# A change to a kernel

A Trainium2 kernel in raw Bass. Each change is traced through the code before it is run; then its result is given, and at the end why.

## The inputs

From the reference program:

~~~python
D_MODEL = 1024
BATCH = 1
SEQ = 256
DEPTH = 2
CTX_LEN = 256
GRID_W = 64
F_GROUPS = 4
F_GROUP_DIM = D_MODEL // 16
F_WIDTH = F_GROUPS * F_GROUP_DIM
G_HEADS = 4
G_HEAD_DIM = D_MODEL // 16
G_WIDTH = G_HEADS * G_HEAD_DIM
CHUNK = 128
A_HEADS = 8
A_NOPE = D_MODEL // 16
A_ROPE = D_MODEL // 32
A_V = D_MODEL // 16
A_QK = A_NOPE + A_ROPE
A_WIDTH = A_HEADS * A_V
Q_LORA = D_MODEL // 4
KV_LORA = D_MODEL // 8
MIX_WIDTH = F_WIDTH + G_WIDTH + A_WIDTH
IN_WIDTH = 2 * F_WIDTH + 3 * G_WIDTH + Q_LORA + KV_LORA + A_ROPE + A_WIDTH
ROPE_BASE = 10000.0
EPS = 1e-6
Q_BLOCK = 128
DEPTH_2 = 1
HEAD_DIM = 64
N_HEADS = 8
DILATED_GROUPS = ((128, 1), (512, 4), (2048, 16))
N_GROUPS = len(DILATED_GROUPS)
ATTN_WIDTH = N_HEADS * HEAD_DIM
CONV_CHANNELS = 512
CONV_WIDTH = 31
D_FF = -(-8 * D_MODEL // (3 * 256)) * 256
ROPE_THETA = 10000.0
BLOCK = 128
LN_EPS = 1e-5
QKV_COLS = N_GROUPS * 3 * ATTN_WIDTH
IN_COLS = QKV_COLS + 2 * CONV_CHANNELS + 2 * D_MODEL
def setup_inputs(seed=0):
    out = dict(first_inputs(seed))
    for name, value in second_inputs(seed + 1).items():
        if name != "x":
            out[name + "_2"] = value
    return out
def setup_inputs(seed=0):
    import zlib
    import numpy as np
    out = dict(_drawn_inputs(seed))
    spreads = {}
    factors = {'ctx': 5.461,
     'b_mod': 5.493,
     'norm_g': 7.166,
     'g_ln_g': 8.0,
     'g_bs': 8.0,
     'q_a_g': 8.0,
     'w_uq': 2.822,
     'kv_a_g': 8.0,
     'q_norm_g': 8.0,
     'k_norm_g': 8.0,
     'conv_b_2': 200.0,
     'conv_ln_g_2': 130.523,
     'conv_ln_b_2': 200.0,
     'ln1_b_2': 2.76,
     'ln2_b_2': 2.884,
     'conv_w_2': 4.691,
     'w_conv_out_2': 3.876}
    for name, (base, spread) in spreads.items():
        noise = np.random.default_rng([zlib.crc32(name.encode()), seed]).standard_normal(out[name].shape)
        drawn = base * np.exp(spread * noise) if base else spread * noise
        out[name] = __import__('jax').numpy.asarray(drawn.astype(out[name].dtype))
    for name, factor in factors.items():
        out[name] = (out[name] * factor).astype(out[name].dtype)
    return out
~~~

## The kernel

This version passes the check below. Parts that the changes do not touch are left out, as marked.

~~~python
import math
from contextlib import ExitStack
import numpy as np
import concourse.bass as bass
from concourse import mybir
F32 = mybir.dt.float32
F32R = mybir.dt.float32r
I32 = mybir.dt.int32
ALU = mybir.AluOpType
ACT = mybir.ActivationFunctionType
AX = mybir.AxisListType
P = 128
# ... lines 13 to 15 left out
KD = D // P
# ... lines 17 to 22 left out
NHL = 5
# ... lines 24 to 26 left out
def const_layout():
    items = [
        ("cvec", 8 * 2), ("bmod", 2 * 24), ("ng", 2 * 8), ("eps", 4), ("sel", 2),
        ("ones", 128), ("ident", 128),
# ... lines 31 to 50 left out
for _nm, _w in (("fin", 256), ("fgate", 256), ("gu", 256), ("gv", 256), ("ggate", 256), ("cq", 256), ("ckv", 128), ("kr", 32), ("agate", 512)):
# ... lines 52 to 58 left out
class Sig:
    def __init__(self, sem, step=1):
        self.sem, self.step, self.n, self.at, self.counting = sem, step, 0, {}, True
    def up(self, key=None):
        self.n += self.step
        if key is not None and self.counting:
            self.at[key] = self.n
        return self.sem, self.step
    def mark(self, key):
        if self.counting:
            self.at[key] = self.n
# ... lines 70 to 76 left out
    def wait_ge(self, *points):
        top = {}
        for p in points:
            if p is not None:
                top[p[0].name] = max(top.get(p[0].name, p), p, key=lambda x: x[1])
        for name, (sem, v) in top.items():
            if v > self.seen.get(name, 0):
                self.seen[name] = v
                self.e.wait_ge(sem, v)
class Psum:
    def __init__(self, ps):
# ... lines 88 to 115 stand in the diff
        b = self.bank.get(key, 0)
        return self.ps[parts, b * 512 + at:b * 512 + at + n]
class Weights:
    def __init__(self, K):
        self.K, self.plan, self.splits, self.rank, self.of, self.given, self.given_raw = K, [], [], [], {}, {}, {}
# ... lines 121 to 123 left out
    def take(self, key, desc, n, split):
        c = self.pos
        self.pos += 1
        if c == len(self.plan):
            self.plan.append((desc, n, split))
            self.rank.append(len(self.splits))
            self.of[key] = c
            if split:
                self.splits.append(c)
        return c
# ... lines 134 to 144 left out
    def ahead(self, key, n):
        c = self.of.get(key, 0)
        for j in range(min(self.rank[c] + n + 1, len(self.splits))):
            i = self.splits[j]
            if any(not self.plan[u][2] for u in range(c, i - NRAW + 1)):
                break
# ... lines 151 to 153 left out
def geometry(K):
    G = []
    for l in range(2):
# ... lines 157 to 166 left out
        g.tiles = list(range(g.x0 // P, 4))
# ... lines 168 to 170 left out
        g.ckv = area(TT)
# ... lines 172 to 174 left out
        g.cq = area(2 * N).rearrange("p (k n) -> p k n", k=2)
# ... lines 176 to 179 left out
        g.V = area(4 * 512).rearrange("p (t n) -> p t n", t=4)
# ... lines 181 to 183 left out
        g.K = area(8 * TT).rearrange("p (h n) -> p h n", h=8)
# ... lines 185 to 213 left out
FIRST = (("cq", 0), ("cq", 1), ("ckv", 0), ("fin", 0), ("fin", 1), ("fgate", 0))
def wkey(l, nm, m):
    return (l, nm, m, 1) if l == 0 and (nm, m) in FIRST else (l, nm, m)
# ... lines 217 to 219 left out
assert sum(n for _, n in PARTS) == KF
MODS0 = ((0, 4), (0, 5), (1, 2), (1, 3), (1, 0), (1, 1))
def mod_order(jobs):
    out = []
    for i, a in enumerate(jobs):
        out.append(("g", a, 0))
        if i:
            out.append(("t", jobs[i - 1], 0))
        out += [("g", a, g) for g in (1, 2, 3)]
    out.append(("t", jobs[-1], 0))
    return out
MODSTEPS0 = mod_order(MODS0)
# ... lines 232 to 242 left out
def tensor_program(K, e):
    pe, M, A, V, LO, W, ps, C = Eng(e), K.mm, K.act, K.dve, K.lo, K.W, K.ps, K.C
    hh, hl = K.hh, K.hl
    def weights(key, desc, n, split=True):
        c = W.take(key, desc, n, split)
# ... lines 248 to 252 left out
    def lin(key, wname, l, cols, kk, xh, xl, N, xw, hold=False):
        free = ps.take(key, hold=hold)
        c, wh, wl = weights(key, (wname, l, tuple(kk), cols), len(kk) * P)
        o = ps.ap(key, N)
        pe.wait_ge(*free)
# ... lines 258 to 267 left out
    def lin_first(key, wname, l, cols, n, xh, xl, N, xw):
        free = ps.take(key, hold=True)
        c, wh, wl = weights(key, (wname, l, tuple(range(KD)), cols), KD * P)
        o = ps.ap(key, N)
        pe.wait_ge(*free)
# ... lines 273 to 280 left out
        key, c, wh, wl, n = begun
# ... lines 282 to 291 left out
    def lin_many(specs, xw):
        got = []
        for key, wname, l, cols, xh, xl, N in specs:
            free = ps.take(key)
            got.append((weights(key, (wname, l, tuple(range(KD)), cols), KD * P), free))
        for k in range(KD):
            b = slice(k * P, (k + 1) * P)
            pe.wait_ge(xw(k))
            for (key, wname, l, cols, xh, xl, N), ((c, wh, wl), free) in zip(specs, got):
                o = ps.ap(key, N)
                pe.wait_ge(*free)
                e.matmul(o, wh[:, b], xh(k), start=k == 0, stop=False, skip_group_check=True)
                e.matmul(o, wh[:, b], xl(k), start=False, stop=False, skip_group_check=True)
                if k == KD - 1:
                    e.matmul(o, wl[:, b], xh(k), start=False, stop=True, skip_group_check=True).then_inc(*M.up(key))
                    W.given[c] = M.now()
                else:
                    e.matmul(o, wl[:, b], xh(k), start=False, stop=False, skip_group_check=True)
    def lin_tm(key, wname, l, cols, n, xh, xl, tiles, per, xw, side=None):
        free = []
        for t in tiles:
            free += ps.take((*key, t))
        for g in range(0, KD, per):
            kk = range(g, min(g + per, KD))
            c, wh, wl = weights((*key, "w", g // per), (wname, l, tuple(kk), cols), len(kk) * n)
            pe.wait_ge(*free)
# ... lines 318 to 334 left out
    def mod_g(l, n, g):
        key = ("mod", l, n)
        if g == 0:
            pe.wait_ge(*ps.take(key, hold=True))
        pe.wait_ge(A["c32"])
        early = l == 0 and n in EARLY
        if early:
            i = 4 * EARLY.index(n) + g
            pe.wait_ge(K.m_in[i]["in"])
            w = K.early(i)
        else:
            c, w, _ = weights((*key, g), ("w_mod", l, (2 * g, 2 * g + 1), (512 * n, 512)), 1024, split=False)
        for j in range(2):
            k = 2 * g + j
            o = ps.ap(key, 512, parts=slice(32 * (k % 3), 32 * (k % 3) + 32))
            i = e.matmul(o, K.c32[:, 32 * k:32 * k + 32], w[:, j * 512:(j + 1) * 512], start=k < 3, stop=k > 4, skip_group_check=True)
        i.then_inc(*M.up(key if g == 3 else None))
        if not early:
            W.given[c] = M.now()
        if g == 3:
            ps.drop(key)
    def mod_t(l, n):
        key = ("modT", l, n)
        pe.wait_ge(A["row", l, n], *ps.take(key))
        for j in range(4):
            i = e.transpose(ps.ap(key, 96, P * j), K.modrow[0:96, j * P:(j + 1) * P], C("ident", 0, 96, 96))
        i.then_inc(*M.up(key))
    def mod_step(what, a, g):
        if what == "g":
            mod_g(*a, g)
        else:
            mod_t(*a)
    def token_sums(key, nt):
        pe.wait_ge(V[(*key, "acc")], *ps.take((*key, "s")))
        for j in range(nt):
            i = e.matmul(ps.ap((*key, "s"), 1, j), K.acc[:, j * P:(j + 1) * P], C("ones", 0, 1), start=True, stop=True, skip_group_check=True)
        i.then_inc(*M.up((*key, "s")))
    def spread(key, n):
# ... lines 373 to 384 stand in the diff
    def first(i, a):
        nm, m = FIRST[i]
        key = (0, nm, m)
        free = ps.take(key, hold=True) if a == 0 else ()
# ... lines 389 to 391 left out
        pe.wait_ge(*free)
# ... lines 393 to 402 left out
    for i in range(3):
        first(i, 0)
    for g in range(4):
# ... lines 406 to 418 stand in the diff
        xh, xl, XH, XL = (lambda k: hh[:, k, cs]), (lambda k: hl[:, k, cs]), (lambda k: hh[:, k, :]), (lambda k: hl[:, k, :])
        ht = lambda k: V["h", l, k]
        M.mark(("go", l))
        def spec(nm, m, full=False):
            return (l, nm, m), "w_in", l, (OFF[nm] + P * m, P), XH if full else xh, XL if full else xl, TT if full else N
        def inp(nm, m, full=False):
            key, w, l_, cols, xh_, xl_, n = spec(nm, m, full)
            lin(key, w, l_, cols, range(KD), xh_, xl_, n, ht)
        if l == 0:
# ... lines 428 to 434 stand in the diff
            pe.wait_ge(*ps.take((l, "kf")))
        lin_tm((l, "gvkr"), "w_in", l, (("gvkr",), 288), 288, XH, XL, tiles, 3, ht, side=(l, "kf") if l else None)
        pe.wait_ge(*free_st, A[l, "cqsq", 1])
        for t in tiles:
            for m in range(2):
                j = (t - tiles[0]) * P
                i = e.matmul(ps.ap(st, 1, t), K.sq[:, m * 512 + j:m * 512 + j + P], C("ones", 0, 1), start=m == 0, stop=m == 1, skip_group_check=True)
        i.then_inc(*M.up((l, "cqsum")))
        pe.wait_ge(A[l, "ckvsq"])
        for t in range(4):
            i = e.matmul(ps.ap(st, 1, 4 + t), K.acc[:, t * P:(t + 1) * P], C("ones", 0, 1), start=True, stop=True, skip_group_check=True)
        i.then_inc(*M.up(st))
        ps.drop(st)
        if l == 1:
            pe.wait_ge(A[l, "kf"], *ps.take((l, "kfT")))
# ... lines 450 to 452 left out
        def kv_proj(p):
            pe.wait_ge(K.ukv_in["ukv", l], A[l, "ckv"])
            for t in (2 * p, 2 * p + 1):
                pe.wait_ge(*ps.take((l, "kn", t)))
                e.matmul(ps.ap((l, "kn", t)), g.ckv[:, t * P:(t + 1) * P], g.wkv[:, 0:512], start=True, stop=True, skip_group_check=True).then_inc(*M.up((l, "kn", t)))
                pe.wait_ge(*ps.take((l, "v", t)))
                e.matmul(ps.ap((l, "v", t)), g.ckv[:, t * P:(t + 1) * P], g.wkv[:, 512:1024], start=True, stop=True, skip_group_check=True).then_inc(*M.up((l, "v", t)))
        def q_proj(p):
            pe.wait_ge(K.uq_in["uq", l], A[l, "cq", 1])
            for t in (2 * p, 2 * p + 1):
                pe.wait_ge(*ps.take((l, "q", t), 2))
                for cc, w in ((0, 512), (512, 256)):
                    for m in range(2):
                        i = e.matmul(ps.ap((l, "q", t), w, cc), g.cq[:, m, t * P - x0:(t + 1) * P - x0], K.uq[:, m * 768 + cc:m * 768 + cc + w],
                                     start=m == 0, stop=m == 1, skip_group_check=True)
                i.then_inc(*M.up((l, "q", t)))
        def heads_T(nm, p, x, y):
            pe.wait_ge(V[l, "rope", nm, p])
            for h0 in (0, 4):
                key = (l, nm + "T", p, y, h0)
                pe.wait_ge(*ps.take(key))
# ... lines 474 to 476 left out
        def spatial():
            c, ws, _ = weights((l, "gws"), ("g_ws", l, (0, 1, 2, 3), (0, 128)), 512, split=False)
            pe.wait_ge(V[l, "gvn"])
            for m in range(2):
                pe.wait_ge(*ps.take((l, "sp", m)))
# ... lines 482 to 488 left out
        def fourier():
            c, wf, _ = weights((l, "fmix"), ("w_fmix", l, (0, 1), (0, 256)), 512, split=False)
            pe.wait_ge(K.c1["cst"])
            for i, nm in enumerate(("c64", "s64")):
                pe.wait_ge(*ps.take((l, "w12", i)))
                e.matmul(ps.ap((l, "w12", i)), C(nm), wf, start=True, stop=True, skip_group_check=True).then_inc(*M.up((l, "w12", i)))
            W.given[c] = M.now()
            if l:
                inp("fgate", 0)
            pe.wait_ge(A[l, "w12", 1], A[l, "fin", 1])
            for t in tiles:
                pe.wait_ge(*ps.take((l, "vf", t)))
# ... lines 501 to 504 left out
            inp("fgate", 1)
            for m in range(2):
                pe.wait_ge(*ps.take((l, "dft", m)))
                for s in range(2 if l == 0 else 1):
                    o = ps.ap((l, "dft", m), 256, 256 * s)
                    q = s if l == 0 else 1
                    for t in range(2):
                        tk = 2 * q + t
                        pe.wait_ge(V[l, "vf", tk])
# ... lines 514 to 522 stand in the diff
            fourier()
            for y in range(2):
                heads_T("k", 0, 0, y)
            for y in range(2):
                heads_T("q", 0, 1, y)
            kv_proj(1)
        else:
# ... lines 530 to 532 left out
            inp("ggate", 0)
            inp("gu", 0)
            inp("ggate", 1)
# ... lines 536 to 542 left out
        def scores(i):
# ... lines 544 to 546 left out
            pe.wait_ge(*K.heads_done(l, "q", t // 2, t % 2), *K.heads_done(l, "k", 0), *(K.heads_done(l, "k", 1) if t >= 2 else []), *ps.take(key))
            e.matmul(ps.ap(key, n), g.Q[0:96, t % 2, h, :], g.K[0:96, h, 0:n], start=True, stop=True, skip_group_check=True).then_inc(*M.up(key))
        def turned(i):
            nk = 2 if items[i][0] < 2 else 4
            key = (l, "pT", i)
            pe.wait_ge(V[l, "p", i], *ps.take(key))
# ... lines 553 to 556 left out
        def values(i):
# ... lines 558 to 560 left out
            if h == 0:
                pe.wait_ge(*ps.take(key, hold=True))
# ... lines 563 to 568 left out
            n.then_inc(*M.up((l, "pv", i)))
            if h == 6:
                M.mark(key)
                ps.drop(key)
# ... lines 573 to 579 stand in the diff
            if l == 0 and i == 7:
                q_proj(1)
            if l == 0 and i == 5:
                heads_T("k", 1, 0, 0)
# ... lines 584 to 589 left out
            if steps:
                mod_step(*steps.pop(0))
# ... lines 592 to 595 left out
            if i in BESIDE[l]:
                nm, m = BESIDE[l][i]
                if nm == "gws":
                    spatial()
                    M.mark(("hread", l))
                else:
                    inp(nm, m)
            if i >= ni:
                begun.append(lin_first((l, "wout", i - ni), "w_out", l, (P * (i - ni), P), 4, xh, xl, N, mt))
        for s in steps:
            mod_step(*s)
        for b in begun:
# ... lines 608 to 620 stand in the diff
    M.mark(("go", 2))
    x2h, x2l = (lambda k: hh[:, k, 0:256]), (lambda k: hl[:, k, 0:256])
    xt = lambda k: V["x2", k]
    for m in range(4):
# ... lines 625 to 627 left out
    def heads2():
        gi, w = late.pop(0)
        for t in range(2):
            key = ("tT", gi, w, t)
            pe.wait_ge(V["turn", gi, w, t], *ps.take(key))
# ... lines 633 to 646 left out
    def scores2(i):
        qb, h = ITEMS2[i]
        w = (qb + 1) * P
        pe.wait_ge(A["heads2"], *ps.take(("s2", i), 2), *ps.take(("s2", i + 1), 2))
# ... lines 651 to 655 left out
    def turned2(i):
        n = 3 * (ITEMS2[i][0] + 1)
        key = ("p2T", i)
        pe.wait_ge(V["p2", i], *ps.take(key, 2))
# ... lines 660 to 663 left out
    def values2(i):
        qb, h = ITEMS2[i]
        nb = qb + 1
        key = ("o2", qb)
        if h == 0:
            pe.wait_ge(*ps.take(key, hold=True))
# ... lines 670 to 676 left out
        if h == 6:
            M.mark(key)
            ps.drop(key)
    def conv_sums():
        pe.wait_ge(V["cn", "acc"], *ps.take(("cn", "m")))
        e.matmul(ps.ap(("cn", "m"), 256), C("ones"), K.acc[:, 0:256], start=True, stop=True, skip_group_check=True).then_inc(*M.up(("cn", "m")))
    for i in range(19):
# ... lines 684 to 687 left out
        if i == 7:
            token_sums(("cn2",), 2)
# ... lines 690 to 700 left out
    M.mark("attn2")
    for m in range(0, KD, 2):
        c, wh, wl = weights(("ao", m), ("w_attn_out_2", 0, (0, 1, 2, 3), (P * m, 2 * P)), 1024)
        for y in range(2):
            pe.wait_ge(V["o2"], *ps.take(("ao", m + y)))
# ... lines 706 to 715 left out
    def ln_sums(nm):
        pe.wait_ge(V[nm, "acc"], *ps.take((nm, "m")))
        e.matmul(ps.ap((nm, "m"), 256), C("ones"), K.acc[:, 0:256], start=True, stop=True, skip_group_check=True).then_inc(*M.up((nm, "m")))
        pe.wait_ge(*ps.take((nm, "v")))
        for k in range(KD):
            pe.wait_ge(A[nm, "sq", k])
            z = k % 4 * 256
            e.matmul(ps.ap((nm, "v"), 256), C("ones"), K.sq[:, z:z + 256], start=k == 0, stop=k == KD - 1, skip_group_check=True).then_inc(*M.up((nm, "v", k)))
    ln_sums("ln1")
    xt3 = lambda k: V["x3", k]
    for f0, nf in PARTS:
        for f in range(nf):
            m = f0 + f
            cc = (P * m, P)
            if m == 0:
                lin_many([(("up" if w == "w_ffn_up_2" else "fg", m), w, 0, cc, x2h, x2l, 256) for w in ("w_ffn_gate_2", "w_ffn_up_2")], xt3)
# ... lines 732 to 737 left out
def scalar_program(K, e):
    ac, M, A, V, HI, W, ps, C = Eng(e), K.mm, K.act, K.dve, K.hi, K.W, K.ps, K.C
    hh, hl, XT = K.hh, K.hl, K.XT
    done = [0]
    def highs(key, n=NHL - 1):
        for j, i in W.ahead(key, n):
            if j < done[0]:
                continue
            done[0] = j + 1
            ac.wait_ge(W.landed(i), W.given.get(W.splits[j - NHL]) if j >= NHL else None)
            e.activation(W.hi(i), W.raw(i), ACT.Copy).then_inc(*HI.up(j))
    def row(l, n, prev):
        ac.wait_ge(M["mod", l, n], M[("modT", *prev)] if prev else None)
        e.activation(K.modrow[0:96, :], ps.ap(("mod", l, n), 512, parts=slice(0, 96)), ACT.Copy).then_inc(*A.up(("row", l, n)))
        ps.give(("mod", l, n), A.now())
    def mod_step(what, a, g, prev):
        if what == "g":
            highs(("mod", *a, g))
            if g == 3:
                row(*a, prev)
    def square(key, src, z, n, *after):
        ac.wait_ge(*after)
        e.activation(K.sq[:, z * 512:z * 512 + n], src, ACT.Square).then_inc(*A.up(key))
    def make_h(l, k):
        for s in range(2):
# ... lines 763 to 765 left out
            e.activation(hh[:, k, c], K.sq[:, z * 256:(z + 1) * 256], ACT.Identity, bias=K.modcol(l, 0, k, s)).then_inc(*A.up(("hh", l, k, s)))
    ac.wait_ge(K.c0["cst"], V["c32z"])
    e.activation(K.c32.rearrange("p (k n) -> p k n", n=32)[:, :, 0:2], C("cvec").rearrange("p (k n) -> p k n", n=2), ACT.Silu).then_inc(*A.up("c32"))
    for k in range(KD):
        ac.wait_ge(K.x_in[k // 2]["x"])
        square(("xsq", 0, k), XT[:, k, :], k % 2, TT, V["xadd", 0, k - 2] if k >= 2 else None)
    row(0, 2, None)
# ... lines 773 to 776 left out
    def first_h(k):
        for s in range(2):
            c = slice(256 * s, 256 * s + 256)
            ac.wait_ge(V["tmp", 0, k, s], V["mod", 0, k // 4])
            e.activation(hh[:, k, c], K.htmp[:, k, c], ACT.Identity, bias=K.modcol(0, 0, k, s)).then_inc(*A.up(("hh", 0, k, s)))
    def first_highs(i, a):
        highs((0, *FIRST[i], a), 0)
    first_highs(0, 0)
    row(0, 0, (0, 2))
# ... lines 786 to 788 left out
    row(0, 3, (0, 0))
    first_highs(5, 0)
    row(0, 1, (0, 3))
# ... lines 792 to 794 left out
    def layer(l):
        g = K.G[l]
        N, cs, x0, tiles = g.N, g.cs, g.x0, g.tiles
        A.mark(("go", l))
        bar = [M["go", l], A["go", l], V["go", l]]
        def ckv_take():
            key = (l, "ckv", 0)
            ac.wait_ge(M[key], K.c1["cst"], *bar)
            e.activation(g.ckv, ps.ap(key), ACT.Copy, scale=C("kvag", l, 1)).then_inc(*A.up((l, "ckv")))
            ac.wait_ge(M["h", l, "s"])
            e.activation(K.acc[:, :], ps.ap(key), ACT.Square).then_inc(*A.up((l, "ckvsq")))
            ps.give(key, A.now())
        def silu(nm, m, dst):
            key = (l, nm, m)
            highs(wkey(*key))
# ... lines 810 to 812 left out
        def gate(nm, m, dst):
            key = (l, nm, m)
            highs(key)
            ac.wait_ge(M[key], *bar)
            e.activation(dst, ps.ap(key, N), ACT.Tanh, scale=0.5).then_inc(*A.up(key))
        def fin(m):
            key = (l, "fin", m)
            highs(wkey(*key))
            ac.wait_ge(M[key], *bar)
            e.activation(g.fi[:, m, cs], ps.ap(key, N), ACT.Copy).then_inc(*A.up(key))
            ps.give(key, A.now())
        for m in range(2):
            highs(wkey(l, "cq", m))
        highs(wkey(l, "ckv", 0))
        for m in range(2):
            key = (l, "cq", m)
            ac.wait_ge(M[key], K.c1["cst"], *bar)
            e.activation(g.cq[:, m, :], ps.ap(key, N), ACT.Copy, scale=C("qag", 2 * l + m, 1)).then_inc(*A.up(key))
            e.activation(K.sq[:, m * 512:m * 512 + N], ps.ap(key, N), ACT.Square).then_inc(*A.up((l, "cqsq", m)))
            ps.give(key, A.now())
# ... lines 833 to 841 stand in the diff
        ac.wait_ge(M[l, "gvkr"])
        if l == 1:
            e.activation(K.rs[0:32, 0:256], ps.ap((l, "kf"), 256, parts=slice(0, 32)), ACT.Copy).then_inc(*A.up((l, "kf")))
            ps.give((l, "kf"), A.now())
# ... lines 846 to 854 left out
        def kn_take(p, x, *free):
            for y in range(2):
                t = 2 * p + y
                Xy = g.X[x][:, y * 768:(y + 1) * 768].rearrange("p (h d) -> p h d", h=8)
                ac.wait_ge(M[l, "kn", t], V[l, "stat"], *free)
                e.activation(Xy[:, :, 0:64], ps.ap((l, "kn", t)).rearrange("p (h d) -> p h d", h=8), ACT.Copy, scale=g.stat[:, 4 + t:5 + t]).then_inc(*A.up((l, "kn", t)))
                ps.give((l, "kn", t), A.now())
        def q_take(p, x, *free):
            for y in range(2):
                t = 2 * p + y
                ac.wait_ge(M[l, "q", t], V[l, "stat"], *free)
# ... lines 866 to 876 left out
        def w12():
            highs((l, "fmix"))
            for i in range(2):
                key = (l, "w12", i)
                ac.wait_ge(M[key])
                e.activation(g.W12[:, i, :, :], ps.ap(key).rearrange("p (k n) -> p k n", k=2), ACT.Copy).then_inc(*A.up(key))
                ps.give(key, A.now())
# ... lines 884 to 892 stand in the diff
            squares("k", 0, 0, 0, V[l, "krb", 0])
            q_take(0, 1, M[l, "cqsum"])
            squares("q", 0, 1, 1)
# ... lines 896 to 902 left out
        else:
# ... lines 904 to 912 left out
            highs((l, "gu", 0))
# ... lines 914 to 920 left out
        def beside(nm, m):
# ... lines 922 to 925 left out
            elif nm == "gws":
                highs((l, nm))
# ... lines 928 to 932 left out
        def exps(i):
# ... lines 934 to 937 left out
            e.activation(g.Pb[:, z * 512:z * 512 + n], ps.ap((l, "s", i), n), ACT.Exp, bias=g.stat[:, 64 + z:65 + z], accum_out=g.stat[:, 68 + z:69 + z]).then_inc(*A.up((l, "exp", i)))
# ... lines 939 to 943 left out
            e.activation(g.PT[:, y * 512:y * 512 + nk * P], ps.ap((l, "pT", i), nk * P), ACT.Copy).then_inc(*A.up((l, "pt", i)))
            ps.give((l, "pT", i), A.now())
        def out(t):
# ... lines 947 to 953 stand in the diff
            if i - 1 in BESIDE[l]:
                beside(*BESIDE[l][i - 1])
            if l == 0 and i == 0:
# ... lines 957 to 969 left out
            if steps:
                s = steps.pop(0)
                mod_step(*s, prev)
                if s[0] == "g" and s[2] == 3:
                    prev = s[1]
            if 0 <= i - 2 < ni:
                pt(i - 2)
            if i in BESIDE[l] and BESIDE[l][i][0] != "gws":
                highs((l, *BESIDE[l][i]))
# ... lines 979 to 984 left out
            if i >= ni:
                highs((l, "wout", i - ni), 4 - i + ni)
        for s in steps:
            mod_step(*s, prev)
            if s[0] == "g" and s[2] == 3:
                prev = s[1]
        for m in range(KD):
            highs((l, "wout", m))
            ac.wait_ge(V[l, "res", m])
            if l == 0:
                square(("xsq", 1, m), XT[:, m, :], m % 2, TT, V["xadd", 1, m - 2] if m >= 2 else None)
            else:
# ... lines 997 to 1005 stand in the diff
    layer(1)
    g = K.G[2]
    A.mark(("go", 2))
    ac.wait_ge(M["go", 2], A["go", 2], V["go", 2])
    e.dma_start(K.cst[:, C2_TO:C2_TO + C_N - C2_FROM], K.cpack[:, C2_FROM:C_N]).then_inc(*K.c2.up("cst"))
    for m in range(4):
        highs(("cb", m))
# ... lines 1013 to 1015 left out
        highs(("ca", m))
# ... lines 1017 to 1024 left out
    for gi in range(3):
        for w in range(3):
            for q in range(4):
                highs(("qkv", gi, w, "w", q))
# ... lines 1029 to 1037 left out
    def gate(m):
        highs(("gate", m))
# ... lines 1040 to 1042 left out
    def exps2(i):
# ... lines 1044 to 1047 left out
        e.activation(pb, pb, ACT.Exp, bias=g.st2[:, z:z + 1], scale=0.125, accum_out=g.st2[:, 4 + z:5 + z]).then_inc(*A.up(("exp2", i)))
# ... lines 1049 to 1066 left out
    for i in range(19):
# ... lines 1068 to 1076 left out
        for what, m in fills(i):
            if what == "gate":
                gate(m)
            else:
                highs((what, m))
# ... lines 1082 to 1085 left out
    for m in range(KD):
        if m % 2 == 0:
            highs(("ao", m))
        ac.wait_ge(V["mgs", m], M["attn2"])
        e.activation(hh[:, m, 0:256], g.Gt[:, m, :], ACT.Copy, scale=0.5).then_inc(*A.up(("mg", m)))
    for m in range(KD):
        highs(("wo", m))
    def ln_sums(nm):
# ... lines 1094 to 1096 left out
        for k in range(KD):
            z = k % 4 * 256
            ac.wait_ge(V[nm, "c", k], M[nm, "v", k - 4] if k >= 4 else None)
            e.activation(K.sq[:, z:z + 256], XT[:, k, XC], ACT.Square).then_inc(*A.up((nm, "sq", k)))
    ln_sums("ln1")
    def x3(k):
        z = k % 4 * 256
        e.activation(XT[:, k, XC], K.sq[:, z:z + 256], ACT.Identity, bias=C("l1b", k, 1)).then_inc(*A.up(("x3", k)))
    highs(("fg", 0))
    for k in range(KD):
        z = k % 4 * 256
        ac.wait_ge(V["x3t", k])
        e.activation(hh[:, k, 0:256], K.sq[:, z:z + 256], ACT.Identity, bias=C("l1b", k, 1)).then_inc(*A.up(("x3h", k)))
# ... lines 1110 to 1112 left out
    for f0, nf in PARTS:
        for m in range(f0, f0 + nf):
            z = m % 2 * 256
            highs(("fg", m))
# ... lines 1117 to 1119 left out
            highs(("up", m))
            ac.wait_ge(V["fu", m], M["fd", f0 - PARTS[0][1] if f0 == 8 else 8, 7] if f0 else None)
            e.activation(K.fh[:, m - f0, :], K.AF[:, 512 + z:768 + z], ACT.Copy).then_inc(*A.up(("f", m)))
        for m in range(KD):
            highs(("fd", f0, m))
    ln_sums("ln2")
    for k in range(KD):
        ac.wait_ge(V["y", k])
        e.activation(XT[:, k, XC], XT[:, k, XC], ACT.Identity, bias=C("l2b", k, 1)).then_inc(*A.up(("y", k)))
def vector_program(K, e):
    dv, M, A, V, HI, LO, W, ps, C = Eng(e), K.mm, K.act, K.dve, K.hi, K.lo, K.W, K.ps, K.C
    hh, hl, XT = K.hh, K.hl, K.XT
    done = [0]
    def lows(key, n=NHL - 2):
        for j, i in W.ahead(key, n):
            if j < done[0]:
                continue
            done[0] = j + 1
            dv.wait_ge(HI[j])
            e.tensor_tensor(W.lo(i), W.raw(i), W.hi(i), ALU.subtract).then_inc(*LO.up(j))
            W.given_raw[i] = LO.now()
# ... lines 1141 to 1150 left out
    def add_up(src, first, key, *after):
        n = src.free_size()
        a = K.acc[:, 0:n]
# ... lines 1154 to 1158 left out
    def bias(l, n):
        key = ("modT", l, n)
        o = K.mod[:, l * 48 + 8 * n:l * 48 + 8 * n + 8].rearrange("p (j s) -> p j s", s=2)
        dv.wait_ge(M[key], K.c0["cst"])
        e.tensor_reduce(o, ps.ap(key).rearrange("p (j q n) -> p j n q", j=4, q=4)[:, :, 0:2, 0:3], AX.X, ALU.add).then_inc(*V.up())
        ps.give(key, V.now())
        dv.wait_ge(V.now())
        e.tensor_tensor(o, o, C("bmod", 24 * l + 4 * n, 4).unsqueeze(2).broadcast_to([P, 4, 2]), ALU.add).then_inc(*V.up(("mod", l, n)))
        if n in (2, 3):
            dv.wait_ge(V.now())
            e.scalar_tensor_tensor(out=o, in0=o, scalar=1.0, in1=C("ng", 8 * l + 4 * (n - 2), 4).unsqueeze(2).broadcast_to([P, 4, 2]), op0=ALU.add, op1=ALU.mult).then_inc(*V.up(("mod", l, n)))
# ... lines 1170 to 1178 left out
    def h_tmp(l, k):
        for s in range(2):
            c = slice(256 * s, 256 * s + 256)
            z = (2 * k + s) % 4
            dv.wait_ge(M["h", l, "b"], V["mod", l, 2 + k // 4], V["mod", l, k // 4], V["h", l, k - 2] if k >= 2 else V["h", l, "acc"])
            e.scalar_tensor_tensor(out=K.sq[:, z * 256:(z + 1) * 256], in0=XT[:, k, c], scalar=K.modcol(l, 1, k, s), in1=ps.ap(("h", l, "b"))[:, c],
# ... lines 1185 to 1187 left out
    def h_low(l, k):
        for s in range(2):
# ... lines 1190 to 1192 left out
            e.scalar_tensor_tensor(out=hl[:, k, c], in0=K.sq[:, z * 256:(z + 1) * 256], scalar=K.modcol(l, 0, k, s), in1=hh[:, k, c], op0=ALU.add, op1=ALU.subtract).then_inc(*V.up(("h", l, k)))
# ... lines 1194 to 1200 left out
    for k in range(KD):
        add_up(K.sq[:, k % 2 * 512:k % 2 * 512 + 512], k == 0, ("xadd", 0, k), A["xsq", 0, k])
    V.mark(("h", 0, "acc"))
    rstd(("h", 0), 4, D, EPS)
    bias(0, 2)
    def first_tmp(k):
        for s in range(2):
            c = slice(256 * s, 256 * s + 256)
            dv.wait_ge(A["rb"], V["mod", 0, 2 + k // 4])
# ... lines 1210 to 1215 left out
    def first_lows(i, a):
        lows((0, *FIRST[i], a), 0)
# ... lines 1218 to 1220 left out
    bias(0, 0)
# ... lines 1222 to 1224 left out
    bias(0, 3)
# ... lines 1226 to 1228 left out
    bias(0, 1)
# ... lines 1230 to 1232 left out
    def layer(l):
        g = K.G[l]
        N, cs, x0, tiles = g.N, g.cs, g.x0, g.tiles
        V.mark(("go", l))
# ... lines 1237 to 1243 stand in the diff
        dv.wait_ge(K.c1["cst"])
        tab = []
        for i, nm in enumerate(("gqr", "gkr")):
            g32 = C(nm, 32 * l, 32)
# ... lines 1248 to 1256 left out
        V.mark((l, "tab"))
        st = ps.ap((l, "st"), 8)
        t0 = tiles[0]
        dv.wait_ge(M[l, "st"])
        e.tensor_scalar(g.stat[:, t0:4], st[:, t0:4], 1.0 / 256, EPS, ALU.mult, ALU.add).then_inc(*V.up())
        e.tensor_scalar(g.stat[:, 4:8], st[:, 4:8], 1.0 / 128, EPS, ALU.mult, ALU.add).then_inc(*V.up())
# ... lines 1263 to 1271 stand in the diff
        mu, va, vu, vw = (g.stat[:, 16 * i:16 * i + n] for i in (1, 2, 4, 5))
        dv.wait_ge(A[l, "gv", 3])
        e.tensor_reduce(mu, Gv, AX.X, ALU.add).then_inc(*V.up())
        dv.wait_ge(V.now())
# ... lines 1276 to 1288 left out
        def fourier():
            if l:
                lows((l, "fgate", 0))
# ... lines 1292 to 1295 left out
            lows((l, "fgate", 1))
# ... lines 1297 to 1301 left out
        def kv_take(p, x, *free):
            for y in range(2):
                t = 2 * p + y
                Xy = g.X[x][:, y * 768:(y + 1) * 768].rearrange("p (h d) -> p h d", h=8)
                dv.wait_ge(A[l, "gv", 3], A[l, "krT"] if l else None, *free)
# ... lines 1307 to 1314 left out
        def spatial():
# ... lines 1316 to 1323 left out
            V.mark((l, "sp"))
# ... lines 1325 to 1385 left out
        else:
# ... lines 1387 to 1399 left out
            lows((l, "ggate", 0))
            hscale("k", 1, 2, 2)
            gate("ggate", 0, g.ug[:, 0, :])
            lows((l, "gu", 0))
# ... lines 1404 to 1406 left out
            lows((l, "ggate", 1))
# ... lines 1408 to 1444 left out
            e.tensor_tensor(o3, ps.ap((l, "o", t)).rearrange("p (k n) -> p k n", k=4), o3, ALU.mult).then_inc(*V.up((l, "og", t)))
            ps.give((l, "o", t), V.now())
        def out(t):
# ... lines 1448 to 1454 stand in the diff
            else:
                lows(("mod", *a, g_))
        for i in range(ni + 3):
# ... lines 1458 to 1492 left out
            if steps:
                mod_step(*steps.pop(0))
            if 0 <= i - 3 and items[i - 3][1] == 7:
                out_gate(items[i - 3][0])
            if i in BESIDE[l] and BESIDE[l][i][0] != "gws":
                lows((l, *BESIDE[l][i]))
# ... lines 1499 to 1504 left out
            if i >= ni:
                lows((l, "wout", i - ni), min(3, 4 - i + ni))
        for s in steps:
            mod_step(*s)
        for k in range(4, 8):
            V.mark((l, "mix", k))
        for m in range(KD):
            key = (l, "wout", m)
            lows(key)
            for s in range(2):
                if s == 0 and l == 1:
                    continue
                c = slice(256 * s, 256 * s + 256)
# ... lines 1518 to 1534 stand in the diff
    g = K.G[2]
    V.mark(("go", 2))
    bar = [M["go", 2], A["go", 2], V["go", 2]]
# ... lines 1538 to 1541 left out
    taps = list(TAPS)
    def conv_taps(n):
        for _ in range(min(n, len(taps))):
# ... lines 1545 to 1551 left out
    for m in range(4):
        lows(("cb", m))
        lows(("ca", m))
# ... lines 1555 to 1560 left out
        key = ("qkv", gi, w, t)
# ... lines 1562 to 1573 left out
    for gi in range(3):
        for w in range(3):
            for q in range(4):
                lows(("qkv", gi, w, "w", q))
# ... lines 1578 to 1607 left out
    def conv_out(m):
        lows(("cout", m))
# ... lines 1610 to 1612 left out
    def conv_centre():
# ... lines 1614 to 1616 left out
        for k in range(4):
            add_up(K.sq[:, k % 2 * 512:k % 2 * 512 + 256], k == 0, ("cnadd", k), A["cnsq", k], M["cn", "m"])
        V.mark(("cn2", "acc"))
# ... lines 1620 to 1630 left out
    for i in range(19):
# ... lines 1632 to 1636 left out
        if i == 4:
            assert not taps
            for k in range(4):
                add_up(g.CV[:, k, :], k == 0, ("cn", "acc"), M["h", 1, "s"])
# ... lines 1641 to 1646 left out
        for what, m in fills(i):
            if what == "cout":
                conv_out(m)
            else:
                lows((what, m))
# ... lines 1652 to 1656 left out
    for m in range(KD):
        if m % 2 == 0:
            lows(("ao", m))
# ... lines 1660 to 1667 left out
    for m in range(KD):
        lows(("wo", m))
# ... lines 1670 to 1672 left out
        add_up(XT[:, m, XC], m == 0, ("ln1", "acc"), M["cn2", "s"])
    def ln_wide(nm):
# ... lines 1675 to 1677 left out
        v, y, w = K.rs[:, 0:256], K.rs[:, 256:512], K.acc[:, 0:256]
# ... lines 1679 to 1684 left out
    def x3_low(k):
        z = k % 4 * 256
        dv.wait_ge(A["x3h", k])
        e.scalar_tensor_tensor(out=hl[:, k, 0:256], in0=K.sq[:, z:z + 256], scalar=C("l1b", k, 1), in1=hh[:, k, 0:256], op0=ALU.add, op1=ALU.subtract).then_inc(*V.up(("x3", k)))
    dv.wait_ge(V.now())
    for k in range(KD):
        z = k % 4 * 256
        dv.wait_ge(A["x3", k - 4] if k >= 4 else None, V.now())
        e.scalar_tensor_tensor(out=K.sq[:, z:z + 256], in0=XT[:, k, XC], scalar=C("l1g", k, 1), in1=r, op0=ALU.mult, op1=ALU.mult).then_inc(*V.up(("x3t", k)))
# ... lines 1694 to 1696 left out
    for f0, nf in PARTS:
        for m in range(f0, f0 + nf):
            z = m % 2 * 256
            lows(("fg", m))
            lows(("up", m))
            h = K.AF[:, 512 + z:768 + z]
            dv.wait_ge(M["up", m], A["fg", m], V["f", m - 2] if m >= 2 else None)
            e.tensor_tensor(h, K.AF[:, z:z + 256], ps.ap(("up", m), 256), ALU.mult).then_inc(*V.up(("fu", m)))
# ... lines 1705 to 1707 left out
        for m in range(KD):
            key = ("fd", f0, m)
            lows(key)
# ... lines 1711 to 1713 left out
            if f0 + nf == KF:
                add_up(XT[:, m, XC], m == 0, ("ln2", "acc"))
# ... lines 1716 to 1719 left out
def sync_program(K, e):
# ... lines 1721 to 1728 left out
    def chunks(a, b):
        nonlocal at
        for c in range(a, b):
            _, n, split = W.plan[c]
# ... lines 1733 to 1748 left out
def build(nc, cpack, xin, wpack, wmod, wuq, wukv, out):
    with ExitStack() as ctx:
        K = State()
# ... lines 1752 to 1755 left out
        K.cpack, K.xin, K.wpack, K.wmod, K.wuq, K.wukv, K.out = cpack, xin, wpack, wmod, wuq, wukv, out
        K.NAF = 22408
        K.cst = sb("cst", [P, C_SB])
        K.XT = sb("XT", [P, KD, TT])
        K.hh = sb("hh", [P, KD, TT], F32R)
        K.hl = sb("hl", [P, KD, TT], F32R)
        K.raw = sb("raw", [P, NRAW * CH])
        K.whi = sb("whi", [P, NHL * CH], F32R)
        K.wlo = sb("wlo", [P, NHL * CH], F32R)
        K.AF = sb("AF", [P, K.NAF])
        K.wk = sb("wk", [P, 1536])
        K.sq, K.rs = K.wk[:, 0:1024], K.wk[:, 1024:1536]
        K.acc = sb("acc", [P, 512])
        K.mean = K.acc[:, 256:512]
        K.mod = sb("mod", [P, 96])
        K.modrow = sb("modrow", [P, 512])
        K.nrm = sb("nrm", [P, 12])
        K.uq = sb("uq", [P, 1536])
        K.c32 = sb("c32", [P, 256])
        K.rtab = sb("rtab", [P, 256])
        pst = ctx.enter_context(nc.psum_tensor("ps", [P, 8 * 512], F32))
        K.htmp = K.AF[:, 16384:20480].rearrange("p (k n) -> p k n", k=KD)
        K.rb = K.AF[:, 20480:20992]
        K.fh, K.fl = K.hh[:, :, 256:512], K.hl[:, :, 256:512]
        K.ch, K.cl = K.hh[:, 0:4, 256:512], K.hl[:, 0:4, 256:512]
        K.oh, K.ol = K.hh[:, 4:8, 256:512], K.hl[:, 4:8, 256:512]
# ... lines 1782 to 1786 left out
        def modcol(l, what, k, s):
            c = l * 48 + 8 * (what * 2 + k // 4) + 2 * (k % 4) + s
            return K.mod[:, c:c + 1]
# ... lines 1790 to 1793 left out
        K.C, K.modcol, K.heads_done, K.early = const, modcol, heads_done, early
        K.mm, K.act, K.dve, K.hi, K.lo = sig("mm_done"), sig("act_done"), sig("dve_done"), sig("w_high"), sig("w_low")
        K.s_raw = [sig(f"raw_in{i}", 16) for i in range(NRAW)]
        K.x_in = [sig(f"x_in{i}", 16) for i in range(4)]
        K.m_in = [sig(f"mod_in{i}", 16) for i in range(16)]
        K.c0, K.c1, K.c2, K.uq_in, K.ukv_in, K.s_out = (sig(n, 16) for n in ("c0_in", "c1_in", "c2_in", "uq_in", "ukv_in", "out_done"))
        sigs = [K.mm, K.act, K.dve, K.hi, K.lo, *K.s_raw, *K.x_in, *K.m_in, K.c0, K.c1, K.c2, K.uq_in, K.ukv_in, K.s_out]
        K.ps, K.W = Psum(pst), Weights(K)
        K.G = geometry(K)
# ... lines 1803 to 1805 left out
        assert sum(P * n for _, n, _ in plan) == WTOTAL, sum(n for _, n, _ in plan)
# ... lines 1807 to 1812 left out
        def _(e):
            tensor_program(K, e)
        @block.sync
        def _(e):
            sync_program(K, e)
        @block.scalar
        def _(e):
            scalar_program(K, e)
        @block.vector
        def _(e):
            vector_program(K, e)
    return plan
def tables():
# ... lines 1826 to 1833 left out
    for nm, m in (("c64", np.cos(b)), ("s64", np.sin(b))):
# ... lines 1835 to 1838 left out
    c["ones"] = np.ones((128, 128), f32)
# ... lines 1840 to 1842 left out
    row = np.repeat(np.arange(4, dtype=f32), 64)
    col = np.tile(np.arange(64, dtype=f32), 4)
    ar, ac = (row[:, None] * inv[None]).astype(f32), (col[:, None] * inv[None]).astype(f32)
# ... lines 1846 to 1867 left out
def kernel(**inputs):
# ... lines 1869 to 1891 left out
    for nm, src in (("gq", "q_norm_g"), ("gk", "k_norm_g")):
        z = np.ones((P, 2), f32)
# ... lines 1894 to 1904 left out
    for nm, (off, n) in C_AT.items():
# ... lines 1906 to 1911 left out
    for (name, l, ks, cc), n, _ in plan:
# ... lines 1913 to 1931 left out
~~~

## The check

Each version is built for the chip and then run in the instruction-level simulator with its race detector on. The run must end, and the outputs must be finite and agree with the reference within bounds. A version can fail by a data race, a semaphore race, a deadlock, NaN or inf, wrong values, a read of memory that it has not written, or a refusal by the build. The simulator fills memory that was never written with NaN and refuses most reads of bytes that still belong to an earlier tile. The race detector takes semaphore waits and drains, with what follows from them, as order. Queue order serves between TensorE's matmuls and transposes, except in the row-tile case below; on another engine it does not order a compute instruction's write after an earlier compute instruction's read, whatever the distance. It also counts as data races, when nothing orders them, two engines on one PSUM bank and 32-partition quadrant, reads included; two matmuls from different row tiles of one tiling mode into one bank and quadrant; and two Pool instructions in which different Q7 cores both read or both write the same 16 partitions, the cores being counted from each operand's start partition. A wait on an engine's compute instruction covers its earlier compute instructions. Most reads of SBUF or PSUM bytes last written under another tensor's name are refused, padding included.

## Change 1, to the kernel above

~~~diff
--- before.py
+++ after.py
@@ -88,28 +88,27 @@
         self.ps, self.bank, self.freed = ps, {}, {}
         self.begin()
     def begin(self):
-        self.i, self.holder, self.held = 0, [None] * 8, set()
+        self.clock, self.holder, self.held, self.age = 0, [None] * 8, set(), [0] * 8
     def take(self, key, n=1, hold=False):
-        for _ in range(16):
-            i = self.i % 8
-            if i + n <= 8 and not any(j in self.held for j in range(i, i + n)):
-                break
-            self.i += 1
-        else:
+        free = [i for i in range(9 - n) if not any(j in self.held for j in range(i, i + n))]
+        if not free:
             raise RuntimeError("no PSUM bank is free")
-        self.i = i + n
+        i = min(free, key=lambda i: (max(self.age[i:i + n]), i))
+        self.clock += 1
         self.bank[key] = i
         out = []
         for j in range(i, i + n):
             if self.holder[j] is not None:
                 out += self.freed.get(self.holder[j], [])
-            self.holder[j] = key
+            self.holder[j], self.age[j] = key, self.clock
             if hold:
                 self.held.add(j)
         return out
     def drop(self, key, n=1):
+        self.clock += 1
         for j in range(self.bank[key], self.bank[key] + n):
             self.held.discard(j)
+            self.age[j] = self.clock
     def give(self, key, *points):
         self.freed[key] = points
     def ap(self, key, n=512, at=0, parts=slice(0, P)):
@@ -373,12 +372,14 @@
         pe.wait_ge(V[(*key, "dg")], *ps.take((*key, "b"), hold=True))
         e.matmul(ps.ap((*key, "b"), n), C("ones"), K.rs[:, 0:n], start=True, stop=True, skip_group_check=True).then_inc(*M.up((*key, "b")))
     pe.wait_ge(K.c0["cst"])
-    for g in range(4):
-        mod_g(0, 2, g)
+    mod_g(0, 2, 0)
+    mod_g(0, 2, 1)
     token_sums(("h", 0), 4)
-    mod_t(0, 2)
+    mod_g(0, 2, 2)
+    mod_g(0, 2, 3)
     spread(("h", 0), TT)
     ps.drop(("h", 0, "b"))
+    mod_t(0, 2)
     for g in range(4):
         mod_g(0, 0, g)
     mod_t(0, 0)
@@ -406,13 +407,11 @@
         mod_g(0, 3, g)
     first(3, 0)
     mod_t(0, 3)
+    for g in range(4):
+        mod_g(0, 1, g)
     first(4, 0)
-    mod_g(0, 1, 0)
-    mod_g(0, 1, 1)
+    mod_t(0, 1)
     first(5, 0)
-    mod_g(0, 1, 2)
-    mod_g(0, 1, 3)
-    mod_t(0, 1)
     def layer(l):
         g = K.G[l]
         N, cs, x0, tiles = g.N, g.cs, g.x0, g.tiles
@@ -428,7 +427,7 @@
             for i in range(len(FIRST)):
                 first(i, 1)
         else:
-            lin_many([spec("cq", 0), spec("cq", 1), spec("ckv", 0, True)], ht)
+            lin_many([spec("cq", 0), spec("cq", 1), spec("ckv", 0, True), spec("fin", 0), spec("fin", 1)], ht)
         st = (l, "st")
         free_st = ps.take(st, hold=True)
         if l == 1:
@@ -514,9 +513,6 @@
                         e.matmul(o, g.Vf[:, tk, m * P:(m + 1) * P], C("c256", 256 * t, 256), start=t == 0, stop=False, skip_group_check=True)
                         i = e.matmul(o, g.Vf[:, tk, 256 + m * P:256 + (m + 1) * P], C("s256", 256 * t, 256), start=False, stop=t == 1, skip_group_check=True)
                 i.then_inc(*M.up((l, "dft", m)))
-        if l:
-            inp("fin", 0)
-            inp("fin", 1)
         kv_proj(0)
         if l == 0:
             q_proj(0)
@@ -573,7 +569,7 @@
         ni = len(items)
         begun = []
         mt = lambda k: V[l, "mix", k]
-        steps = list(MODSTEPS0) if l == 0 else mod_order(((1, 5),))
+        steps = list(MODSTEPS0) if l == 0 else mod_order(((1, 4), (1, 5)))
         for i in range(ni + 3):
             if i < ni:
                 scores(i)
@@ -608,13 +604,17 @@
             lin_rest(b, xh, xl, N, mt)
         for m in range(len(begun), KD):
             lin((l, "wout", m), "w_out", l, (P * m, P), range(KD), xh, xl, N, mt)
+        if l == 0:
+            key = ("h", 1, "s")
+            pe.wait_ge(V["h", 1, "acc"], *ps.take(key))
+            for j in range(4):
+                e.matmul(ps.ap(key, 1, j), K.acc[:, j * P:(j + 1) * P], C("ones", 0, 1), start=j == 0, stop=False, skip_group_check=True).then_inc(*M.up("acc1"))
+            pe.wait_ge(A["xsq", 1, KD - 1])
+            for j in range(4):
+                i = e.matmul(ps.ap(key, 1, j), K.sq[:, 512 + j * P:512 + (j + 1) * P], C("ones", 0, 1), start=False, stop=j == 3, skip_group_check=True)
+            i.then_inc(*M.up(key))
     layer(0)
-    token_sums(("h", 1), 4)
-    for g in range(3):
-        mod_g(1, 4, g)
     spread(("h", 1), TT)
-    mod_g(1, 4, 3)
-    mod_t(1, 4)
     ps.drop(("h", 1, "b"))
     layer(1)
     g = K.G[2]
@@ -833,9 +833,9 @@
         ckv_take()
         e.dma_start(K.uq[:, :], K.wuq[l]).then_inc(*K.uq_in.up(("uq", l)))
         e.dma_start(g.wkv, K.wukv[l]).then_inc(*K.ukv_in.up(("ukv", l)))
+        fin(0)
+        fin(1)
         if l == 0:
-            fin(0)
-            fin(1)
             silu("fgate", 0, g.fg[:, 0, :])
         for i in range(3):
             highs((l, "gvkr", "w", i))
@@ -884,9 +884,6 @@
         def gv_squares():
             ac.wait_ge(V[l, "gvc"])
             e.activation(g.gsq[:, 0:256 * len(tiles)], g.gv[:, tiles[0] * 256:1024], ACT.Square).then_inc(*A.up((l, "gvsq")))
-        if l:
-            fin(0)
-            fin(1)
         kn_take(0, 0)
         gv_squares()
         if l == 0:
@@ -947,7 +944,7 @@
             ac.wait_ge(V[l, "og", t], M["hread", l])
             e.activation(hh[:, 4:8, t * P:(t + 1) * P], g.ag[:, :, t * P - x0:(t + 1) * P - x0], ACT.Copy, scale=0.5).then_inc(*A.up((l, "oh", t)))
         ni = len(items)
-        steps, prev = (list(MODSTEPS0), (0, 1)) if l == 0 else (mod_order(((1, 5),)), (1, 4))
+        steps, prev = (list(MODSTEPS0), (0, 1)) if l == 0 else (mod_order(((1, 4), (1, 5))), (1, 1))
         for i in range(ni + 3):
             if i < ni:
                 exps(i)
@@ -997,9 +994,6 @@
                 ac.wait_ge(M["hread", l])
                 e.activation(hh[:, m, 0:256], XT[:, m, 256:512], ACT.Copy).then_inc(*A.up(("x2h", m)))
     layer(0)
-    for g in range(4):
-        highs(("mod", 1, 4, g))
-    row(1, 4, (1, 1))
     ac.wait_ge(M[0, "wout", 7])
     for k in range(KD):
         make_h(1, k)
@@ -1237,7 +1231,7 @@
         bar = [M["go", l], A["go", l], V["go", l]]
         def gate_in(nm, m):
             lows((l, nm, m))
-        for nm, m in FIRST if l == 0 else FIRST[:3]:
+        for nm, m in FIRST if l == 0 else FIRST[:5]:
             lows(wkey(l, nm, m))
         for i in range(3):
             lows((l, "gvkr", "w", i))
@@ -1263,9 +1257,6 @@
         ps.give((l, "st"), V.now())
         rsqrt(g.stat[:, t0:8], g.stat[:, 120 + t0:128], g.stat[:, 128 + t0:136])
         V.mark((l, "stat"))
-        if l:
-            lows((l, "fin", 0))
-            lows((l, "fin", 1))
         n = 4 * len(tiles)
         Gv = g.gv[:, t0 * 256:1024].rearrange("p (g d) -> p g d", d=64)
         G2 = g.gsq[:, 0:1024 - t0 * 256].rearrange("p (g d) -> p g d", d=64)
@@ -1448,7 +1439,7 @@
             dv.wait_ge(A[l, "oh", t], V[l, "og", t])
             e.scalar_tensor_tensor(out=hl[:, 4:8, t * P:(t + 1) * P], in0=g.ag[:, :, t * P - x0:(t + 1) * P - x0], scalar=0.5, in1=hh[:, 4:8, t * P:(t + 1) * P], op0=ALU.mult, op1=ALU.subtract).then_inc(*V.up((l, "ol", t)))
         ni = len(items)
-        steps = list(MODSTEPS0) if l == 0 else mod_order(((1, 5),))
+        steps = list(MODSTEPS0) if l == 0 else mod_order(((1, 4), (1, 5)))
         def mod_step(what, a, g_):
             if what == "t":
                 bias(*a)
@@ -1518,17 +1509,14 @@
                 dv.wait_ge(M[key], V["mod", l, 4 + m // 4])
                 e.scalar_tensor_tensor(out=XT[:, m, c], in0=ps.ap(key)[:, 256 * s - x0:256 * s - x0 + 256], scalar=K.modcol(l, 2, m, s), in1=XT[:, m, c], op0=ALU.mult, op1=ALU.add).then_inc(*V.up((l, "res", m)))
             ps.give(key, V.now())
-            if l == 0:
+            if l == 0 and m < KD - 1:
                 add_up(K.sq[:, m % 2 * 512:m % 2 * 512 + 512], m == 0, ("xadd", 1, m), A["xsq", 1, m])
+                V.mark(("h", 1, "acc"))
             else:
                 dv.wait_ge(A["x2h", m], M["hread", l])
                 e.tensor_tensor(hl[:, m, 0:256], XT[:, m, 256:512], hh[:, m, 0:256], ALU.subtract).then_inc(*V.up(("x2", m)))
     layer(0)
-    V.mark(("h", 1, "acc"))
     rstd(("h", 1), 4, D, EPS)
-    for g in range(4):
-        lows(("mod", 1, 4, g))
-    bias(1, 4)
     dv.wait_ge(M[0, "wout", 7])
     make_h(1, range(KD))
     layer(1)
~~~

### Trace

1. Hunks in order.
- Psum: round-robin choice becomes least-recently-used (`age`, `clock`); touches all 8 banks.
- Tensor prologue: `token_sums` and `spread` move between `mod_g(0,2,*)`; `mod_t(0,2)` moves after the spread.
- `mod_g(0,1,*)` moves ahead of `first(4,0)`, and `mod_t(0,1)` ahead of `first(5,0)`.
- Layer 1 `lin_many` takes five specs; the later `inp("fin", …)` pair goes.
- Layer 1 `steps` gains job (1,4) in all three programs; the standalone (1,4) work goes.
- Tensor, end of layer 0: ("h",1,"s") is summed from `K.acc` and from `K.sq[:, 512:1024]`.
- Scalar: `fin(0)`, `fin(1)` run for both layers at one place; `prev` becomes (1,1).
- Vector: `FIRST[:5]`; the later fin lows go; the branch after `res` becomes `if l == 0 and m < KD - 1`, with the mark of ("h",1,"acc") inside it.

2. Psum. `free` lists starts whose banks are not held, and `min` takes the oldest. With n=1 each take stamps a fresh clock, so five takes without holds give five different banks. For n=2, starts 0 to 7 minus the last give i in 0..6, in bounds. The previous holder's points are still returned through `out += self.freed.get(...)`. Each take also returns the points that free the bank. The allocator keeps its contract.

3. Prologue order. `mod_g(0,2,0)` holds one bank, then `token_sums(("h",0),4)` takes another, waiting on `V[("h",0,"acc")]`. That needs the squares on ScalarE, which wait only on `x_in`, `xadd` and earlier work, not on row (0,2). `spread` waits for V "dg" from `rstd`, which precedes `bias(0,2)` on VectorE. `mod_t(0,2)` then waits `A["row",0,2]`, whose source M["mod",0,2] is the fourth group, issued before the spread. Could the sums interrupt the open mod accumulation? They sit in another bank, so their `start=True` clears nothing of it. This order advances.

4. Does moving `mod_t(0,1)` before `first(5,0)` make a cycle? ScalarE runs `first_highs(5,0)` and then `row(0,1,(0,3))`. Split 5 needs `W.given` of split 0, which is set by `first(0,0)`, issued far earlier. Bank count: during `mod_g(0,1,*)`, before `first(4,0)`, four FIRST banks are held plus the mod bank, leaving three; `mod_t` comes after `first(4,0)`, with five FIRST banks held and the mod bank dropped, and finds one. At `first(5,0)` five are held. No bank shortage and no cycle in the printed lines; the ScalarE and VectorE lines between are left out.

5. Layer 1 `lin_many` with five. NHL is 5 high slots. `highs((1,"cq",0))` with n=4 covers ranks r to r+4, which are cq0, cq1, ckv, fin0 and fin1. `lows` with n=3 covers r to r+3, and `lows` of cq1 reaches r+4, needing `HI[r+4]`, which the first `highs` call issued. `highs((1,"cq",1))` wants r+5 and waits for `given` of r, set at k=7 of the group. That group needs the five highs, the five lows, V["h",1,k] and the points that free its banks, none of which is behind that wait. Banks: five distinct, as step 2 shows. The `give` calls for cq, ckv and fin follow on ScalarE, `fin` now after `ckv_take` and the two `dma_start` calls. Where g.fi lies in AF is left out, so its reuse at the earlier time cannot be seen; `*bar` remains on the write.

6. Extra mod job in layer 1. Three programs use the same `mod_order(((1, 4), (1, 5)))`: ten steps. First row copy waits `M[("modT",1,1)]`, from the last job of MODS0. `V["mod",1,4]` and `V["mod",1,5]` are used only at `res`, after the steps are drained. The lists agree.

7. Token sums for layer 1. Seven squares, m=0..6, should go into `K.acc` and the eighth is read from `K.sq`. `square(("xsq",1,7), …, m % 2)` puts it at z=1, columns 512 to 1023, and TensorE reads `K.sq[:, 512 + j*P:…]`: the same bytes. `pe.wait_ge(A["xsq",1,KD-1])` covers the write. Is the accumulation sound? Start is set only at j=0 and clears the bank's bits; j=1..3 then overwrite their clear columns, and the second loop adds. That follows the Trainium skill's page on PSUM: only the first matmul in the bank clears, and the groups use disjoint columns. `V["h",1,"acc"]` marks the count after the last executed `add_up`, m=6. Values would be right, provided VectorE gets past m=7.

8. VectorE at layer 0, m=7. The condition `l == 0 and m < KD - 1` is false at m=7, since KD is 1024/128=8. The arm is a bare `else:`, so layer 0 enters the code meant for layer 1: `dv.wait_ge(A["x2h", m], M["hread", l])` with m=7, then a write of `hl[:, 7, 0:256]` and `V.up(("x2", 7))`.

9. Who increments to A["x2h",7]? On ScalarE the sole line is `e.activation(hh[:, m, 0:256], XT[:, m, 256:512], ACT.Copy).then_inc(*A.up(("x2h", m)))`, in the arm where l is not 0. `Sig.up` records counts under `counting`, and waits use later keys of other programs, so positions come from a counting run; the lookup lines are left out. The recorded point is the ScalarE count at the end of layer 1.

10. Can ScalarE get there? Before that line it executes `ac.wait_ge(V[l, "res", m])` with l=1, m=7. V[1,"res",7] is incremented by VectorE inside `layer(1)`, after `layer(0)` ends. VectorE's waits sit in its own instruction stream, in order, and it is stopped in layer 0. Even sooner, ScalarE reaches `make_h(1, k)`, which needs VectorE's layer 1 work after `rstd(("h",1),…)`. TensorE does the sums of step 7 and then stops in `spread(("h",1), TT)` at `V[("h",1,"dg")]`. No engine can release another.

11. Might the wait be dropped? In this call, whose two points are on different semaphores, `Eng.wait_ge` skips a point only when it is None or at or below `seen`. VectorE has seen only ScalarE counts of layer 0 by then, and x2h of layer 1 lies above them. So the wait is emitted.

12. Weighing. The stop of steps 8 to 11 is on every schedule. The printed changes (allocator, five-bank group, split sums) order their accesses, with some lines unseen for g.fi and the prologue. The forecast is that VectorE waits for ever at the tail of layer 0 for a ScalarE increment of layer 1, and the other engines stop behind it: a deadlock.

Verdict before the run: it deadlocks (chance of passing: 3 in 100).

### Result

The version deadlocked.

~~~text
DeadlockException: Deadlock detected!
simulate(): machine quiescent with 33 timeline(s) still parked — deadlock:
  core 0 I-10241: parked on SemWait { wait: SyncWait { sync_type: semaphore, id: 96, ant_name: Some("barrier_Pool_Activation_PE_DVE_SP_gather"), wait_mode: sem_ge_imm, wait_value: Some(4), wait_reg: None }, receive_overhead_ns: 8 }
  core 0 I-1413: parked on SemWait { wait: SyncWait { sync_type: semaphore, id: 102, ant_name: Some("dve_done"), wait_mode: sem_ge_imm, wait_value: Some(348), wait_reg: None }, receive_overhead_ns: 29 }
  core 0 I-6128: parked on SemWait { wait: SyncWait { sync_type: semaphore, id: 104, ant_name: Some("w_low"), wait_mode: sem_ge_imm, wait_value: Some(36), wait_reg: None }, receive_overhead_ns: 0 }
  core 0 I-6891: parked on SemWait { wait: SyncWait { sync_type: semaphore, id: 102, ant_name: Some("dve_done"), wait_mode: sem_ge_imm, wait_value: Some(349), wait_reg: None }, receive_overhead_ns: 8 }
[cut]
~~~

## Trying a fix

Step 8 found it: `m < KD - 1` sends layer 0, m=7 into the layer 1 arm. The printed `dve_done` waits for 348 and 349 fit the stalled `spread` and `make_h`; likely `w_low` 36 is the starved loader. The repair must skip only the last add.

~~~diff
--- before.py
+++ after.py
@@ -1510,7 +1510,8 @@
                 e.scalar_tensor_tensor(out=XT[:, m, c], in0=ps.ap(key)[:, 256 * s - x0:256 * s - x0 + 256], scalar=K.modcol(l, 2, m, s), in1=XT[:, m, c], op0=ALU.mult, op1=ALU.add).then_inc(*V.up((l, "res", m)))
             ps.give(key, V.now())
-            if l == 0 and m < KD - 1:
-                add_up(K.sq[:, m % 2 * 512:m % 2 * 512 + 512], m == 0, ("xadd", 1, m), A["xsq", 1, m])
-                V.mark(("h", 1, "acc"))
+            if l == 0:
+                if m < KD - 1:
+                    add_up(K.sq[:, m % 2 * 512:m % 2 * 512 + 512], m == 0, ("xadd", 1, m), A["xsq", 1, m])
+                    V.mark(("h", 1, "acc"))
             else:
                 dv.wait_ge(A["x2h", m], M["hread", l])
~~~

Layer 0 at m=7 now emits neither an add nor the wait on `x2h`, so VectorE reaches `rstd`. TensorE still adds the eighth square, and its wait on `xsq` 7 plus the later `spread` order the reuse of `K.sq`. The remaining risk is what the deadlock hid: the earlier `fin` writes to `g.fi`, whose place is not printed, and the five-spec group. The printed waits and counts hold, so a pass is likelier than not. Chance of passing: 80 in 100.

The patched version passed the check.

The run confirms that with layer 0 kept out of the `else:` arm the program ends with right values; the patched version was not run on a chip. The patch cures the fault and gives up nothing of the change. No hunk was tested alone. Tying `dve_done` 348 and 349 to `spread` and `make_h`, and `w_low` 36 to the loader, guesses at left-out lines. The printed part of the message shows no wait on `act_done`, so that VectorE stands at `x2h` 7 is read from the code and borne out by the patched run. The printed lines show no other place to mend.

## Why change 1 failed

The rule comes from the code: a wait whose increment depends on the waiter's own later work never ends. The Trainium skill's page on debugging hangs lists unsatisfiable semaphore waits as a cause of kernel hangs, so a chip would hang too (not run). Before the change, the plain `if l == 0:` kept every trip of layer 0 out of the other arm.

The trace in hindsight. The forecast was right, by the true cause. Steps 8 to 10 decided it. One detail of step 1 is false: only `token_sums` moves between the `mod_g(0,2,*)` calls, while `spread` stays after the last of them and only comes ahead of `mod_t(0, 2)`, as step 3 has it; the verdict does not rest on it. The patched version changes only the branch after `res`, so its pass settles for the simulator the doubts left on the bank choice, the five-product group, the split token sums and the earlier `fin` calls, as they stand together. Step 4 rested on left-out lines of `first` and of the two prologues, step 5 on the unprinted place of `g.fi`, and step 9 on the unprinted lookup in `Sig`.

To carry over. When the condition of an `if` with an `else` is narrowed, run each case that it drops through the `else` and find, for each wait there, which engine increments it and whether that increment first needs work that the waiter does only after the wait.
